# A change to a kernel

A Trainium2 kernel in raw Bass. Each change is traced through the code before it is run; then its result is given, and at the end why.

## The inputs

From the reference program:

~~~python
D_MODEL = 1024
BATCH = 1
SEQ = 512
DEPTH = 2
DEC_BATCH = 8
DEC_SEQ = 1
PAST_LEN = 1024
PAGE_SIZE = 128
N_HEADS = 16
HEAD_DIM = D_MODEL // N_HEADS
N_KV_HEADS = 4
GROUP = N_HEADS // N_KV_HEADS
ROPE_FRACTION = 4
ROPE_THETA = 500000.0
N_IDX_HEADS = 8
IDX_DIM = 64
TOPK_MAX = 256
D_FF = 2816
CONV_W = 3
Q_BLOCK = 128
N_MIXERS = 2
N_A_LAYERS = (DEPTH + 1) // 2
N_B_LAYERS = DEPTH // 2
EPS = 1e-6
FORGET_BIAS_MEAN = 4.0
QKV_COLS = (N_HEADS + 2 * N_KV_HEADS) * HEAD_DIM
IN_A_COLS = QKV_COLS + N_IDX_HEADS * IDX_DIM + IDX_DIM + N_IDX_HEADS
IN_B_COLS = QKV_COLS + N_HEADS
A_SPLITS = (N_HEADS * HEAD_DIM, (N_HEADS + N_KV_HEADS) * HEAD_DIM, QKV_COLS,
            QKV_COLS + N_IDX_HEADS * IDX_DIM, QKV_COLS + N_IDX_HEADS * IDX_DIM + IDX_DIM)
B_SPLITS = (N_HEADS * HEAD_DIM, (N_HEADS + N_KV_HEADS) * HEAD_DIM, QKV_COLS)
kernel_name = 'hybrid_dsa_fox_convffn_adaln_step'
~~~

The reference program's inputs, by name, type and shape:

~~~text
x_prompt: float32 [1, 512, 1024]
x_sample: float32 [8, 1, 1024]
cache_k_a: float32 [1, 80, 128, 4, 64]
cache_v_a: float32 [1, 80, 128, 4, 64]
cache_kidx_a: float32 [1, 80, 128, 64]
cache_k_b: float32 [1, 80, 128, 4, 64]
cache_v_b: float32 [1, 80, 128, 4, 64]
cache_logf_b: float32 [1, 80, 128, 16]
state_conv: float32 [2, 8, 2, 2816]
page_table: int32 [8, 8]
c_prompt: float32 [1, 1024]
c_sample: float32 [8, 1024]
w_ada: float32 [2, 1024, 6144]
b_ada: float32 [2, 6144]
g_mix: float32 [2, 1024]
g_ffn: float32 [2, 1024]
w_in_a: float32 [1, 1024, 2120]
w_o_a: float32 [1, 1024, 1024]
w_in_b: float32 [1, 1024, 1552]
b_f: float32 [1, 16]
w_o_b: float32 [1, 1024, 1024]
w_up: float32 [2, 1024, 5632]
conv_w: float32 [2, 3, 2816]
conv_b: float32 [2, 2816]
w_down: float32 [2, 2816, 1024]
g_final: float32 [1024]
~~~

## The kernel

This version passes the check below. Parts that the changes do not touch are left out, as marked.

~~~python
from contextlib import ExitStack
import numpy as np
import concourse.bass as bass
from concourse import mybir
F32 = mybir.dt.float32
F32R = mybir.dt.float32r
I32 = mybir.dt.int32
ALU = mybir.AluOpType
ACT = mybir.ActivationFunctionType
AX = mybir.AxisListType
ds = bass.ds
P = 128
D = 1024
SEQ = 512
NS = 8
TOK = SEQ + NS
HT = TOK // 2
KC = D // P
NH, NKV, HD = 16, 4, 64
# ... lines 20 to 22 left out
NPG = PAST // PAGE
# ... lines 24 to 32 left out
QT = SEQ // P
# ... lines 34 to 38 left out
NADA = 6 * D // P
# ... lines 40 to 130 left out
def build(nc, I, O):
    with ExitStack() as ctx:
# ... lines 133 to 135 left out
        def S(name):
            if name not in sems:
                sems[name] = ctx.enter_context(nc.semaphore(name))
            return sems[name]
        ps = ctx.enter_context(nc.psum_tensor("ps", [P, 8, 512], F32))
        def pair(p, rows=P, lo=0):
            return ps[lo:lo + rows, 2 * p:2 * p + 2, 0:HT]
# ... lines 143 to 146 left out
        ones = sb("ones", [P, P])
        zeros = sb("zeros", [P, P])
        epsc = sb("epsc", [P, 1])
# ... lines 150 to 153 left out
        xT = sb("xT", [P, KC, TOK])
# ... lines 155 to 169 left out
        sq = sb("sq", [P, 2, TOK])
        rt = sb("rt", [P, TOK])
# ... lines 172 to 176 left out
        A_N = 19900
        arena = sb("arena", [P, A_N])
        at = [0]
# ... lines 180 to 186 left out
        hT = arena[:, A_N - KC * TOK:A_N].rearrange("p (k t) -> p k t", k=KC)
        xload = part(QT * D, 0).rearrange("p (t d) -> p t d", t=QT)
        xsload = part(D)
        cload = part(D)
# ... lines 191 to 242 left out
        at[0] = A_N - KC * TOK
# ... lines 244 to 259 left out
        ytok = part(2 * D, 0).rearrange("p (b d) -> p b d", b=2)
        ysam = part(D)
        def v520(a):
            return a.rearrange("p (a t) -> p a t", a=2)
# ... lines 264 to 274 left out
        def panel_view(s, cols=PC):
            return ring[:, s, :].rearrange("p (k c) -> p k c", c=PC)[:, :, 0:cols]
# ... lines 277 to 286 left out
        def pages_view(s, cols):
            return ring[:, s, 0:NPG * cols].rearrange("p (j c) -> p j c", c=cols)
        class Chain:
            n = 0
            def __init__(self, eng):
                self.eng = eng
            def link(self, ins):
                Chain.n += 1
                ins.then_inc(S("dve_step"), 1)
                self.eng.wait_ge(S("dve_step"), Chain.n)
# ... lines 297 to 303 left out
        def phase_end(eng, me):
            phase_n[me] += 1
            eng.drain().then_inc(S(f"phase_{me}"), 1)
            for e in ENG:
                if e != me:
                    eng.wait_ge(S(f"phase_{e}"), phase_n[me])
        def settle(dve, n=0):
            dve.memset(scrap[0:1, n:n + 1], 0.0)
        def load_panel(sp, sec, i, j, w, k0, nk, c0, cols=PC):
            s = slot_free(sp, sec, i, j)
            src = w.rearrange("(k p) c -> p k c", p=P)[:, k0:k0 + nk, ds(c0, cols)]
            sp.dma_start(panel_view(s, cols)[:, 0:nk, :], src).then_inc(S(f"ring_full{s}"), 16)
        def load_x(eng, t):
            eng.dma_start(xload[:, t, :], I["x_prompt"][0][t * P:t * P + P, :]).then_inc(S(f"in_x{t}"), 16)
# ... lines 318 to 322 left out
        def gather_rows(pool, out, cache, b):
            rows = cache.rearrange("g (u n) c -> (g u) (n c)", n=NPG)
            return pool.indirect_dma_start(out=out, out_offset=None, in_=rows,
# ... lines 326 to 330 left out
        def _(sp):
# ... lines 332 to 346 left out
            for j, (c0, cols) in enumerate(((NH * HD, PC), (NH * HD + PC, PC), (IK0, 72), (IQ0, PC), (IQ0 + PC, PC))):
                load_panel(sp, "head0", 0, j, wa, 0, KC, c0, cols)
# ... lines 349 to 369 left out
                            for x in range(j - 1, j + 1):
                                load_panel(sp, "ada1", i, x, I["w_ada"][1], 0, KC, (i * 4 + (NUP + 2 + x - NADA // 2)) * PC)
                with sp.Fori(0, 2) as i:
                    for j in range(6):
                        load_panel(sp, f"dn{l}", i, j, I["w_down"][l], *GROUPS[j // 2], (i * 2 + j % 2) * PC)
        def split_high(act, sec, i, j, h, nk=HK, cols=PC):
            s, _, full = fill(sec, i, j)
            if h == 0:
                act.wait_ge(S(full_name(sec, s)), full)
            act.wait_ge(S("w_used"), half_no(sec, i, j, h) + 1)
            act.activation(wH[:, h, 0:nk, 0:cols], panel_view(s)[:, HK * h:HK * h + nk, 0:cols], ACT.Copy).then_inc(S("w_hi"), 1)
        def split_low(eng, sec, i, j, h, nk=HK, cols=PC, sem="w_lo"):
            s, _, _ = fill(sec, i, j)
            eng.wait_ge(S("w_hi"), half_no(sec, i, j, h) + 1)
            eng.tensor_tensor(wL[:, h, 0:nk, 0:cols], panel_view(s)[:, HK * h:HK * h + nk, 0:cols],
                              wH[:, h, 0:nk, 0:cols].bitcast(F32), ALU.subtract).then_inc(S(sem), 1)
        def half_ready(pe, sec, i, j, h):
            s, _, _ = fill(sec, i, j)
            pe.wait_ge(S("w_lo"), half_no(sec, i, j, h) + 1)
            if h == 1:
                pe.sem_inc(S(f"ring_free{s}"), 1)
        def mm_tile(pe, h, t, p, k0, nk, first, last, wait=None):
            for kc in range(nk):
                if wait is not None:
                    wait(k0 + kc)
                for n, (w, mov) in enumerate(((wH, hH), (wH, hL), (wL, hH))):
                    for half in range(2):
                        ins = pe.matmul(ps[:, 2 * p + half, 0:HT], w[:, h, kc, t * P:t * P + P],
                                        mov[:, k0 + kc, half * HT:half * HT + HT],
                                        start=(first and kc == 0 and n == 0), stop=(last and kc == nk - 1 and n == 2))
            return ins
        def mm_half(pe, h, pairs, k0, nk, first, last, wait=None, mid=None):
            for t, p in enumerate(pairs):
                ins = mm_tile(pe, h, t, p, k0, nk, first, last, wait if t == 0 else None)
                if t == 0 and mid is not None:
                    ins.then_inc(S(mid), 1)
            ins.then_inc(S("w_used"), 1)
        def mm_panel(pe, sec, i, j, pairs, wait=None):
            for h in range(2):
                half_ready(pe, sec, i, j, h)
                mm_half(pe, h, pairs, HK * h, HK, h == 0, h == 1, wait)
        def ada_panel(pe, sec, i, j, bank):
            s = panel_ready(pe, sec, i, j)
            for kc in range(KC):
                q = 32 * (kc % 4)
                ins = pe.matmul(ps[q:q + 32, bank, 0:PC], cT[:, kc, :], panel_view(s)[:, kc, :], start=(kc < 4), stop=(kc >= 4))
            panel_used(ins, s)
        early_rows = kmore[:, 0:2 * PC].rearrange("p (b c) -> p b c", b=2)
        early_taps = rt[:, 0:FC * NS].rearrange("p (k c) -> p k c", k=FC)
        def ada_turn(pe, n, x, bank, rows=sq):
            pe.wait_ge(S("ad_row"), n + 1)
            for m in range(2):
                c = CC * m
                ins = pe.matmul(ps[:, bank, c:c + CC], rows[:, x % 2, m * P:m * P + P], const[:, K_SUM:K_SUM + CC], start=True, stop=True)
            ins.then_inc(S("ad_turn"), 1)
        def ada_row(act, sec, i, j, x, bank, rows=sq):
            s, before, _ = fill(sec, i, j)
            act.wait_ge(S(f"ring_free{s}"), before + 1)
            act.activation(rows[:, x % 2, 0:PC], ps[:, bank, 0:PC], ACT.Copy).then_inc(S("ad_row"), 1)
        def ada_result(act, n, bank):
            act.wait_ge(S("ad_turn"), n + 1)
            for m in range(2):
                mt, c = n * 2 + m, CC * m
                ins = act.activation(ada[:, ds(mt, 1), :].rearrange("p o c -> p (o c)"), ps[:, bank, c:c + CC], ACT.Identity,
                                     bias=badaT[:, ds(mt, 1)])
            ins.then_inc(S("ad_out"), 1)
        def pe_ada(pe, sec, panels, n0):
            per = len(RING[sec][0])
            for x in range(panels + 1):
                if x < panels:
                    ada_panel(pe, sec, x // per, x % per, x % 4)
                if x >= 1:
                    ada_turn(pe, n0 + x - 1, x - 1, 4 + (x - 1) % 4)
        def act_ada(act, sec, panels, n0):
            per = len(RING[sec][0])
            for x in range(panels + 1):
                if x < panels:
                    if x >= 2:
                        act.wait_ge(S("ad_turn"), n0 + x - 1)
                    ada_row(act, sec, x // per, x % per, x, x % 4)
# ... lines 450 to 455 stand in the diff
            elif n:
                eng.wait_ge(S(f"dn{n // 2 - 1}_free"), 4 + kc + 1)
# ... lines 458 to 466 stand in the diff
        def add_rows(pe, rows, first, last):
            for half in range(2):
                ins = pe.matmul(ps[:, half, 0:HT], ones[:, :], rows[:, half * HT:half * HT + HT], start=first, stop=last)
            return ins
        def summed(n, kc):
            return KC + 2 * (n - 1) + kc - 5 if n else kc + 1
        def act_square(act, n, kc):
            if n == 0 and kc >= 2:
                act.wait_ge(S("rms_sum"), summed(0, kc - 2))
            if n and kc >= 3:
                act.wait_ge(S("rms_acc"), 5 * (n - 1) + kc - 2)
            x_done(act, n, kc)
            out = rt[:, :] if n and kc == 0 else sq[:, kc % 2, :]
            act.activation(out, xT[:, kc, :], ACT.Square).then_inc(S("rms_sq"), 1)
        def act_rms(act, n):
            for kc in range(KC):
                if n in NEXT and kc == KC - 2:
                    for h in range(2):
                        split_high(act, NEXT[n], 0, 0, h)
                act_square(act, n, kc)
            act_root(act, n)
# ... lines 488 to 503 stand in the diff
                    act.wait_ge(S("rms_t"), n * KC + kc + 1)
                    if kc == 0:
                        act.wait_ge(S("rms_mod"), n + 1)
                    act.activation(hT[:, kc, 0:SEQ], hT[:, kc, 0:SEQ], ACT.Identity, bias=shift[:, kc, 0:1], scale=modA[:, kc, 0:1])\
                        .then_inc(S("rms_v"), 1)
                if kc >= 1:
                    act.wait_ge(S("rms_v"), n * KC + kc)
                    act.wait_ge(S("rms_s"), n * KC + kc)
                    act.activation(hH[:, kc - 1, :], hT[:, kc - 1, :], ACT.Copy).then_inc(S("rms_hi"), 1)
        def pool_rms(pool, n):
            for kc in range(1, KC - 2):
                pool.wait_ge(S("rms_sq"), n * KC + kc + 1)
                pool.tensor_tensor(rt[:, :], rt[:, :], sq[:, kc % 2, :], ALU.add).then_inc(S("rms_acc"), 1)
                pool.wait_ge(S("rms_acc"), 5 * (n - 1) + kc)
        def pool_mod(pool, n, shift):
            pool.wait_ge(S("rms_mod"), n + 1)
            for kc in range(KC):
                hs = hT[:, kc, SEQ:TOK]
                pool.wait_ge(S("rms_t"), n * KC + kc + 1)
                in_turn(pool, pool.tensor_tensor(hs, hs, modA[:, kc, 1:CC], ALU.mult))
                pool.tensor_tensor(hs, hs, shift[:, kc, 1:CC], ALU.add).then_inc(S("rms_s"), 1)
        def dve_gain(dve, n, scale, gain):
            dve.scalar_tensor_tensor(out=modA[:, :, :], in0=scale, scalar=1.0, in1=gain.unsqueeze(2).to_broadcast([P, KC, CC]),
                                     op0=ALU.add, op1=ALU.mult).then_inc(S("rms_mod"), 1)
        def dve_mod(dve, n):
            for kc in range(KC + 2):
                if n and kc < KC:
                    normed(dve, n, kc)
                if kc >= 2:
                    dve.wait_ge(S("rms_hi"), n * KC + kc - 1)
                    dve.tensor_tensor(hL[:, kc - 2, :], hT[:, kc - 2, :], hH[:, kc - 2, :].bitcast(F32), ALU.subtract)\
                        .then_inc(S("rms_lo"), 1)
        def split_input(pe, n):
            return lambda kc: pe.wait_ge(S("rms_lo"), n * KC + kc + 1)
        TILES = [[(0, 0, P, "k"), (0, P, P, "k"), (1, 0, P, "v"), (1, P, P, "v"), (2, 0, 72, "ikw"),
                  (3, 0, P, "iq"), (3, P, P, "iq"), (4, 0, P, "iq"), (4, P, P, "iq")],
                 [(0, 0, P, "k"), (0, P, P, "k"), (1, 0, P, "v"), (1, P, P, "v")]]
        def tiles_in(l, pn):
            return sum(1 for tile in TILES[l] if tile[0] == pn)
        def last_in(l, t):
            return t + 1 == len(TILES[l]) or TILES[l][t + 1][1] == 0
        def head_cols(l, pn):
            return 72 if l == 0 and pn == 2 else PC
        def rotates(l, t):
            return l == 0 and TILES[l][t][3] != "v"
        def turned(l, t):
            return TILES[l][t][3] != "iq"
        def copied(l, t):
            return TILES[l][t][3] in ("k", "ikw")
        def upto(test, l, t):
            return sum(1 for u in range(t + 1) if test(l, u))
        def src_of(l, t):
            return (fm if rotates(l, t) else raw)[:, t % 3, :]
        def pe_fdots(pe):
            s = panel_ready(pe, "fg1", 0, 0)
            for k0 in (0, 4):
                for half in range(2):
                    for q in range(4):
                        ins = pe.matmul(ps[32 * q:32 * q + 32, 6 + half, 0:HT], panel_view(s)[:, k0 + q, 0:32],
                                        hT[:, k0 + q, half * HT:half * HT + HT], start=(k0 == 0), stop=(k0 == 4))
            ins.then_inc(S("gate_pe"), 1)
            pe.sem_inc(S(f"ring_free{s}"), 1)
        def pe_fsum(pe):
            pe.wait_ge(S("fg_raw"), 1)
            pick = const[:, K_SUM + NH:K_SUM + 2 * NH]
            for q in range(QT):
                pe.matmul(ps[:, 5, q * NH:q * NH + NH], fgraw[:, q * P:q * P + P], pick, start=True, stop=True)
            pe.matmul(ps[0:NS, 5, QT * NH:QT * NH + NH], fgraw[:, SEQ:TOK], pick, start=True, stop=True).then_inc(S("gate_pe"), 1)
        def pe_past(pe):
            slot, before, _ = fill("logf", 0, 0)
            pe.wait_ge(S(f"ring_free{slot}"), before + 1)
            pe.wait_ge(S("gate_dve"), 1)
            for n in range(NPG):
                ins = pe.transpose(ps[:, 4 + n // 4, (n % 4) * P:(n % 4) * P + P], cs[:, n * P:n * P + P], ident)
            ins.then_inc(S("gate_pe"), 1)
        def pe_cum(pe):
            pe.wait_ge(S("hd1_raw"), 3)
            pe.wait_ge(S("gate_dve"), 2)
            for kb in range(QT):
                ins = pe.matmul(ps[HD:HD + NH, 0, kb * P:SEQ], lf[:, kb, :], const[:, K_TRI + 384:K_TRI + 384 + SEQ - kb * P],
# ... lines 584 to 592 left out
        def act_gate(act):
            z, e = zf.rearrange("p (t h) -> p t h", t=5), zg.rearrange("p (t h) -> p t h", t=5)
            act.wait_ge(S("gate_pe"), 1)
            act.activation(v520(fgraw), pair(3), ACT.Copy).then_inc(S("fg_raw"), 1)
# ... lines 597 to 599 left out
            act.activation(e, e, ACT.Exp, scale=-1.0).then_inc(S("lf_act"), 1)
            act.wait_ge(S("lf_act"), 2)
            act.activation(e, e, ACT.Ln, bias=ones[:, 0:1]).then_inc(S("lf_act"), 1)
        def act_cum(act):
            act.wait_ge(S("gate_pe"), 4)
            for g in range(NKV):
                act.activation(kaug[HD:HD + NH, g, 0:SEQ], ps[HD:HD + NH, 0, :], ACT.Copy, scale=const[HD:HD + NH, K_HG + g:K_HG + g + 1])
# ... lines 607 to 610 left out
        def dve_gate(dve):
# ... lines 612 to 617 left out
            dve.tensor_tensor(z[:, 0:QT, :], ps[:, 5, 0:QT * NH].rearrange("p (t h) -> p t h", t=QT),
                              bfb[:, :].unsqueeze(1).to_broadcast([P, QT, NH]), ALU.add)
            dve.tensor_tensor(zf[0:NS, QT * NH:5 * NH], ps[0:NS, 5, QT * NH:5 * NH], bfb[0:NS, :], ALU.add).then_inc(S("gate_dve"), 1)
# ... lines 621 to 623 left out
            dve.tensor_tensor(lgx[0:NS, :].rearrange("p (b h) -> p b h", h=NH), const[0:NS, K_E16:K_E16 + P].rearrange("p (b h) -> p b h", h=NH),
                              lf[0:NS, QT, :].unsqueeze(1).to_broadcast([NS, NS, NH]), ALU.mult).then_inc(S("gate_dve"), 1)
            dve.wait_ge(S("gate_pe"), 4)
            dve.tensor_copy(ckS[HD:HD + NH, :], ps[HD:HD + NH, 0, :]).then_inc(S("gate_dve"), 1)
        def dve_cum(dve):
# ... lines 629 to 632 left out
            dve.tensor_reduce(lfT[:, PAST:PAST + 1], ps[:, 1, P:P + NS], AX.X, ALU.add).then_inc(S("lf_past"), 1)
            dve.wait_ge(S("lf_past"), 2)
            ch.link(dve.tensor_tensor_scan(cs, lfT, lfT, 0.0, ALU.add, ALU.bypass))
            dve.tensor_scalar(biasS, cs[:, 0:PAST], cs[:, PAST:PAST + 1], -1.0 / SCALE, ALU.subtract, ALU.mult)
        def pe_head(pe, l):
            tag, sec = f"hd{l}", f"head{l}"
            T = TILES[l]
            for t in range(len(T) + 2):
# ... lines 641 to 652 left out
                if 0 <= u < len(T) and rotates(l, u):
# ... lines 654 to 656 left out
                    rows = min(T[u][2], P) if T[u][3] != "ikw" else HD
                    for half in range(2):
                        ins = pe.matmul(ps[0:rows, 4 + half, 0:HT], swap[0:rows, 0:rows],
                                        raw[0:rows, u % 3, half * HT:half * HT + HT], start=True, stop=True)
                    ins.then_inc(S(f"{tag}_rot"), 1)
                u = t - 2
                if 0 <= u < len(T) and turned(l, u):
                    rows = T[u][2]
# ... lines 665 to 670 left out
                    src = src_of(l, u)
                    for q in range(QT):
                        pe.transpose(ps[:, 6, q * P:q * P + rows], src[0:rows, q * P:q * P + P], ident[0:rows, 0:rows])
                    pe.transpose(ps[0:NS, 7, 0:rows], src[0:rows, SEQ:TOK], ident[0:rows, 0:rows]).then_inc(S(f"{tag}_tr"), 1)
# ... lines 675 to 681 left out
        def act_head(act, l):
            tag = f"hd{l}"
            T = TILES[l]
            def tok_major(t):
                rows, kind = T[t][2], T[t][3]
                act.wait_ge(S(f"{tag}_tr"), upto(turned, l, t))
                src = ps[:, 6, :].rearrange("p (q c) -> p q c", q=QT)[:, :, 0:rows]
                big, new, c0 = {"k": (ktok, knew, P * (t % 2)), "v": (Vt, vnew, P * (t % 2)), "ikw": (ikw, ikws, 0)}[kind]
                act.activation(big[:, 0:QT, c0:c0 + rows], src, ACT.Copy)
                act.activation(new[0:NS, c0:c0 + rows], ps[0:NS, 7, 0:rows], ACT.Copy).then_inc(S(f"{tag}_tok"), 1)
            def keep(src, new, name, n, sem):
                act.wait_ge(S(f"{tag}_tok"), n)
                act.dma_start(O[f"{name}_{'ab'[l]}_p"].rearrange("(t p) c -> p t c", p=P), src).then_inc(S(sem), 16)
                act.dma_start(O[f"{name}_{'ab'[l]}_s"], new[0:NS, :]).then_inc(S(sem), 16)
            sec = f"head{l}"
            for t in range(len(T) + 2):
                if t < len(T):
                    pn, m0, rows, _ = T[t]
# ... lines 700 to 712 left out
                    act.activation(v520(raw[0:rows, t % 3, :]), pair(t % 2, rows), ACT.Copy).then_inc(S(f"{tag}_raw"), 1)
# ... lines 714 to 736 left out
        def dve_head(dve, l):
            tag = f"hd{l}"
            T = TILES[l]
            ch = Chain(dve)
            for t in range(len(T)):
# ... lines 742 to 747 left out
                rows = HD if T[t][3] == "ikw" else P
# ... lines 749 to 751 left out
                dve.tensor_tensor(sq[0:rows, 0, :], raw[0:rows, t % 3, :], const[0:rows, K_COS:K_COS + TOK], ALU.mult)
                dve.wait_ge(S(f"{tag}_rot"), upto(rotates, l, t))
                ch.link(dve.tensor_tensor(v520(sq[0:rows, 1, :]), pair(2, rows), v520(const[0:rows, K_SIN:K_SIN + TOK]), ALU.mult))
# ... lines 755 to 760 left out
                out = iqN[:, t - 5, :] if T[t][3] == "iq" else fm[0:rows, t % 3, :]
                dve.tensor_tensor(out, sq[0:rows, 0, :], sq[0:rows, 1, :], ALU.add).then_inc(S(f"{tag}_fm"), 1)
# ... lines 763 to 774 left out
        def pool_head(pool, l):
            tag = f"hd{l}"
            T = TILES[l]
            for t in range(len(T)):
# ... lines 779 to 784 left out
                src, kind = src_of(l, t), T[t][3]
                if kind == "k":
                    in_turn(pool, pool.tensor_copy(kaug[0:HD, 2 * t, :], src[0:HD, :]))
                    in_turn(pool, pool.tensor_copy(kaug[0:HD, 2 * t + 1, :], src[HD:P, :]))
                    ins = pool.tensor_copy(knT[:, t, :], src[:, SEQ:TOK])
                else:
                    in_turn(pool, pool.tensor_copy(ikT[0:HD, :], src[0:HD, :]))
                    ins = pool.tensor_copy(ikT[HD:P, :], src[0:HD, :])
# ... lines 793 to 906 left out
        def dve_score(dve):
            ch = Chain(dve)
            dve.tensor_tensor(iwx[0:NS, :].rearrange("p (b h) -> p b h", h=NIH), const[0:NS, K_E8:K_E8 + 64].rearrange("p (b h) -> p b h", h=NIH),
                              ikws[0:NS, HD:72].unsqueeze(1).to_broadcast([NS, NS, NIH]), ALU.mult).then_inc(S("sk_iwx"), 1)
            for u in range(3 * NIH):
# ... lines 912 to 915 left out
                if h == 0:
                    ins = dve.tensor_scalar(sc[:, qt - 1, 0:w], x, iw, None, ALU.mult)
                else:
                    ins = dve.scalar_tensor_tensor(out=sc[:, qt - 1, 0:w], in0=x, scalar=iw, in1=sc[:, qt - 1, 0:w], op0=ALU.mult, op1=ALU.add)
                ins.then_inc(S("sc_acc"), 1)
                dve.wait_ge(S("sc_acc"), u + 1)
                if h == NIH - 1:
                    ch.link(dve.tensor_tensor(sc[:, qt - 1, 0:w], sc[:, qt - 1, 0:w], const[:, K_CAU + SEQ - w:K_CAU + SEQ], ALU.add))
        def dve_topk(dve):
            ch = Chain(dve)
            dve.tensor_copy(maskP[:, 0, 0:P], const[:, K_CAU + SEQ - P:K_CAU + SEQ])
            for qt in range(1, QT):
# ... lines 928 to 932 left out
                dve.tensor_scalar(maskP[:, qt, 0:w], sc[:, qt - 1, 0:w], 0.5 * TAKEN, NEG, ALU.is_gt, ALU.mult)
# ... lines 934 to 1030 left out
        def act_raw(act, l, i, n, t):
# ... lines 1032 to 1036 left out
            act.activation(v520(raw2[:, t, :]), pair(QPAIR), ACT.Copy).then_inc(S("at_raw"), 1)
# ... lines 1038 to 1040 left out
        def to_qst(eng, copy, l, n, t):
            eng.wait_ge(S("at_s"), n * NU + 1)
            eng.wait_ge(S("at_qall"), n + 1)
            copy(qst[0:HD, 2 * t, :], raw2[0:HD, t, :])
            copy(qst[0:HD, 2 * t + 1, :], raw2[HD:P, t, :]).then_inc(S("at_q"), 1)
        def act_attn(act, l):
# ... lines 1047 to 1053 left out
            def units(n, nxt):
                for u in range(NU + 2):
                    if u < NU:
# ... lines 1057 to 1060 left out
                        act.activation(Pr[:, u % 2, 0:w], Sm[:, u % 2, 0:w], ACT.Exp, bias=nm[:, u:u + 1],
# ... lines 1062 to 1089 left out
        def dve_attn(dve, l):
            n0 = l * NKV
            def rope(n, t):
                dve.wait_ge(S("at_raw"), n * 2 + (t + 1))
                dve.tensor_tensor(sq[:, 0, :], raw2[:, t, :], const[:, K_COS:K_COS + TOK], ALU.mult).then_inc(S("at_rp"), 1)
                dve.wait_ge(S("at_rot"), n * 2 + (t + 1))
                dve.tensor_tensor(v520(sq[:, 1, :]), pair(QPAIR), v520(const[:, K_SIN:K_SIN + TOK]), ALU.mult).then_inc(S("at_pair"), 1)
                dve.wait_ge(S("at_rp"), n * 2 + (t + 1))
                dve.wait_ge(S("at_pair"), n * 2 + (t + 2))
                dve.tensor_tensor(raw2[:, t, :], sq[:, 0, :], sq[:, 1, :], ALU.add).then_inc(S("at_rope"), 1)
# ... lines 1100 to 1104 left out
            def outputs(g, n, qt):
                dve.wait_ge(S("at_o"), n * NU + (qt * GR + GR))
                dve.reciprocal(rl[:, qt * GR:qt * GR + GR], lsum[:, qt * GR:qt * GR + GR]).then_inc(S("at_rl"), 1)
                dve.wait_ge(S("at_rl"), n * QT + (qt + 1))
                dve.tensor_tensor(On[:, qt % 2, :].rearrange("p (h d) -> p h d", h=GR),
                                  ps[:, 4, 0:PC].rearrange("p (h d) -> p h d", h=GR),
                                  rl[:, qt * GR:qt * GR + GR].unsqueeze(2).to_broadcast([P, GR, HD]), ALU.mult)\
# ... lines 1112 to 1116 left out
            def units(g, n, nxt):
                for u in range(NU + 4):
# ... lines 1119 to 1121 left out
                    if u < NU:
# ... lines 1123 to 1129 left out
                        dve.tensor_tensor_reduce(Sm[:, u % 2, 0:w], ps[:, u % 2, 0:w], mask, SCALE, -3e38, ALU.add, ALU.max, mx[:, u:u + 1])\
                            .then_inc(S("at_sm"), 1)
                        dve.wait_ge(S("at_sm"), n * NU + (u + 1))
                        if l == 0:
                            dve.tensor_scalar(nm[:, u:u + 1], mx[:, u:u + 1], -1.0, None, ALU.mult).then_inc(S("at_nm"), 1)
                        else:
                            c = cq[:, qt, ds(g * GR + hh, 1)]
                            dve.tensor_tensor(mx[:, u:u + 1], mx[:, u:u + 1], c, ALU.add).then_inc(S("at_mc"), 1)
# ... lines 1138 to 1165 left out
            if l == 0:
                assert 4 * NU == 2 * NSEL_S // 8
                dve.wait_ge(S("tk_step"), 1 + 4 * NU)
                dve.tensor_scalar(scs[0:NS, :], scs[0:NS, :], 0.5 * TAKEN, NEG, ALU.is_gt, ALU.mult)
# ... lines 1170 to 1255 left out
        def keys(eng, copy, l, m):
            eng.wait_ge(S("sp_kbt"), m + 1 + 16 * l)
            eng.wait_ge(S("sp_qkb"), m // 4 + 1 + 4 * l)
            copy(vmore[:, m % 4 * 512:m % 4 * 512 + 512], ps[:, KB_BANKS[m % 6], :]).then_inc(S(f"sp_kb{m % 2}"), 1)
        def act_samp(act, l):
# ... lines 1261 to 1265 left out
            act.activation(Pb.rearrange("p (a c) -> p a c", a=2), ps[:, 4:6, :], ACT.Exp, bias=ssm[:, 2:3], scale=SCALE,
                           accum_out=ssm[:, 3:4]).then_inc(S("sp_e"), 1)
            act.activation(ssm[:, 4:5], ssm[:, 0:1], ACT.Exp, bias=ssm[:, 2:3], scale=SCALE).then_inc(S("sp_e"), 1)
# ... lines 1269 to 1282 left out
        def o_low(dve, l, n, cols):
            k = slice(0, KC) if n == 2 else slice(HK * n, HK * n + HK)
            dve.wait_ge(S("o_hi"), 3 * l + n + 1)
            dve.tensor_tensor(hL[:, k, cols], OT[:, k, cols], hH[:, k, cols].bitcast(F32), ALU.subtract).then_inc(S("o_lo"), 1)
        def dve_samp(dve, l):
# ... lines 1288 to 1291 left out
            ch.link(dve.tensor_tensor_reduce(ssm[:, 8:16], ps[:, 6, 0:NS], diag16, 1.0, 0.0, ALU.mult, ALU.add, ssm[:, 0:1]))
            if l == 0:
                ch.link(dve.tensor_tensor(ssm[:, 0:1], ssm[:, 0:1], ps[:, 6, 16:17], ALU.add))
            ch.link(dve.tensor_reduce(ssm[:, 1:2], ps[:, 4:6, :], AX.XY, ALU.max))
            ch.link(dve.tensor_tensor(ssm[:, 1:2], ssm[:, 1:2], ssm[:, 0:1], ALU.max))
            dve.tensor_scalar(ssm[:, 2:3], ssm[:, 1:2], -SCALE, None, ALU.mult).then_inc(S("sp_nm"), 1)
            dve.wait_ge(S("sp_e"), 2 + 2 * l)
            dve.tensor_scalar(pnx, diag16, ssm[:, 4:5], None, ALU.mult).then_inc(S("sp_pb"), 1)
            dve.wait_ge(S("sp_ptr"), 1 + 2 * l)
            dve.tensor_copy(PTs[:, 4:8, :].rearrange("p j c -> p (j c)"), ps[:, 1, :]).then_inc(S("sp_pts"), 1)
            ch.link(dve.tensor_tensor(ssm[:, 3:4], ssm[:, 3:4], ssm[:, 4:5], ALU.add))
            ch.link(dve.reciprocal(ssm[:, 5:6], ssm[:, 3:4]))
            dve.tensor_tensor(ssm[:, 6:7], ssm[:, 5:6], const[:, K_LOW:K_LOW + 1], ALU.mult)
            ch.link(dve.tensor_tensor(ssm[:, 7:8], ssm[:, 5:6], const[:, K_UPP:K_UPP + 1], ALU.mult))
# ... lines 1306 to 1308 left out
            ch.link(dve.tensor_scalar(ovs, ps[:, 7, 0:PC], ssm[:, 6:7], None, ALU.mult))
            dve.scalar_tensor_tensor(out=ovs, in0=ps[:, 7, PC:2 * PC], scalar=ssm[:, 7:8], in1=ovs, op0=ALU.mult, op1=ALU.add)\
# ... lines 1311 to 1319 left out
        def residual(dve, ch, l, chunk, m, p, gate=None):
            row, x = ada[:, l * NADA + chunk * KC + m, :], xT[:, m, :]
            dve.scalar_tensor_tensor(out=x[:, 0:HT], in0=ps[:, 2 * p, 0:HT], scalar=row[:, 0:1], in1=x[:, 0:HT], op0=ALU.mult, op1=ALU.add)
            dve.scalar_tensor_tensor(out=x[:, HT:SEQ], in0=ps[:, 2 * p + 1, 0:SEQ - HT], scalar=row[:, 0:1], in1=x[:, HT:SEQ],
                                     op0=ALU.mult, op1=ALU.add)
            ch(dve.tensor_tensor(tmp8[:, :], ps[:, 2 * p + 1, SEQ - HT:HT], row[:, 1:CC], ALU.mult))
            return dve.tensor_tensor(x[:, SEQ:TOK], x[:, SEQ:TOK], tmp8[:, :], ALU.add)
# ... lines 1327 to 1390 left out
        def act_up(act, l):
            tag = f"up{l}"
            def out(f, t):
# ... lines 1394 to 1397 left out
                act.activation(v520(aS[:, t, 2:2 + TOK]), pair(2 * t), ACT.Copy).then_inc(S("up_afree"), 1)
                act.wait_ge(S("up_afree"), f + (l * FC + 3))
                cw = cwT[:, fr, :].rearrange("p o c -> p (o c)")
                act.activation(cvA[:, t, 0:SEQ], aS[:, t, 0:SEQ], ACT.Identity, scale=cw[:, 20 * l + 16:20 * l + 17],
                               bias=cw[:, 20 * l + 19:20 * l + 20]).then_inc(S("up_c1"), 1)
# ... lines 1403 to 1434 left out
        def dve_up(dve, l):
            tag = f"up{l}"
            def conv(f, t):
# ... lines 1438 to 1441 left out
                dve.scalar_tensor_tensor(out=cvA[:, t, 0:SEQ], in0=aS[:, t, 1:SEQ + 1], scalar=w1, in1=cvA[:, t, 0:SEQ],
                                         op0=ALU.mult, op1=ALU.add).then_inc(S("up_c2"), 1)
                dve.scalar_tensor_tensor(out=cvA[:, t, SEQ:TOK], in0=aS[:, t, SEQ + 2:TOK + 2], scalar=w2,
                                         in1=cs0[:, l, fr, :].rearrange("p o c -> p (o c)"), op0=ALU.mult, op1=ALU.add)
                dve.wait_ge(S("up_c2"), l * FC + f + 1)
                dve.scalar_tensor_tensor(out=cvA[:, t, 0:SEQ], in0=aS[:, t, 2:SEQ + 2], scalar=w2, in1=cvA[:, t, 0:SEQ],
                                         op0=ALU.mult, op1=ALU.add).then_inc(S("up_c3"), 1)
            def gates(done, k):
                dve.wait_ge(S("w_used"), done)
                for t in range(2):
                    f = k * 2 + t
                    dve.wait_ge(S("up_silu"), l * FC + f + 1)
                    dve.tensor_tensor(v520(gT[:, ds(f, 1), :].rearrange("p o t -> p (o t)")), pair(2 * t + 1), v520(cvA[:, t, :]), ALU.mult)\
# ... lines 1455 to 1542 left out
        def dve_taps(dve, ch):
            dve.wait_ge(S("pr_cwe"), 2)
            for l in range(DEPTH):
# ... lines 1546 to 1550 left out
                ch.link(dve.tensor_tensor(cs0[:, l, :, :], st0, tap(16), ALU.mult))
                ch.link(dve.tensor_tensor(u, st1, tap(17), ALU.mult))
                ch.link(dve.tensor_tensor(cs0[:, l, :, :], cs0[:, l, :, :], u, ALU.add))
                ch.link(dve.tensor_tensor(cs0[:, l, :, :], cs0[:, l, :, :], tap(19), ALU.add))
        FIN_GROUPS = 2 * QT + 2
        @block.tensor
        def _(pe):
# ... lines 1558 to 1575 left out
            for x in range(9):
                for kc in (2 * x, 2 * x + 1):
                    if kc < KC:
                        pe_row(pe, 0, kc)
# ... lines 1580 to 1594 left out
            for l in range(DEPTH):
                if l == 1:
                    pe.wait_ge(S("rms_rt"), 3)
# ... lines 1598 to 1613 left out
            for n in range(FIN_GROUPS):
# ... lines 1615 to 1617 left out
                for k in range(4):
                    if t < QT:
                        ins = pe.transpose(ps[:, n % 4, k * P:k * P + P], hT[:, 4 * half + k, t * P:t * P + P], ident)
                    else:
                        ins = pe.transpose(ps[0:NS, n % 4, k * P:k * P + P], hT[:, 4 * half + k, SEQ:TOK], ident)
# ... lines 1623 to 1625 left out
        def _(act):
# ... lines 1627 to 1640 left out
            for n in range(2 * QT):
                t, h = n // 2, n % 2
                act.wait_ge(S("pr_x"), n + 1)
                act.activation(xT[:, 4 * h:4 * h + 4, t * P:t * P + P], ps[:, 6 + h, :].rearrange("p (k c) -> p k c", k=4), ACT.Copy).then_inc(S("pr_xe"), 1)
            act.wait_ge(S("pr_x"), 2 * QT + 1)
            act.activation(xT[:, :, SEQ:TOK], ps[:, 4, 208:272].rearrange("p (k c) -> p k c", k=KC), ACT.Copy).then_inc(S("pr_xe"), 1)
# ... lines 1647 to 1689 left out
            for kc in range(KC):
                act.wait_ge(S("rms_t"), 4 * KC + kc + 1)
                act.activation(hT[:, kc, :], hT[:, kc, :], ACT.Identity, scale=vT[:, 32 + kc:33 + kc])
# ... lines 1693 to 1712 left out
        def _(dve):
            ch = Chain(dve)
            dve.memset(epsc[:, :], EPS)
            dve.memset(ones[:, :], 1.0)
# ... lines 1717 to 1721 left out
            dve.tensor_scalar(idx[:, :], ps[:, 4, 272:272 + NS], 16.0, const[:, K_B16:K_B16 + 1], ALU.mult, ALU.add)
# ... lines 1723 to 1759 left out
        def _(pool):
# ... lines 1761 to 1763 left out
            for l in range(DEPTH):
                base = l * NADA
                if l == 1:
                    pool.wait_ge(S("rms_ri"), 3)
# ... lines 1768 to 1834 left out
_OUTS = [("y_p", (SEQ, D), (1, SEQ, D)), ("y_s", (NS, D), (NS, 1, D)),
# ... lines 1836 to 1847 left out
    arrays, I, O = {}, {}, {}
# ... lines 1849 to 1851 left out
        I[name] = nc.dram_tensor(f"in_{name}", a.shape, mybir.dt.from_np(a.dtype), kind="ExternalInput").ap()
# ... lines 1853 to 1865 left out
~~~

## The check

Each version is built for the chip and then run in the instruction-level simulator with its race detector on. The run must end, and the outputs must be finite and agree with the reference within bounds. A version can fail by a data race, a semaphore race, a deadlock, NaN or inf, wrong values, a read of memory that it has not written, or a refusal by the build. The simulator fills memory that was never written with NaN and refuses most reads of bytes that still belong to an earlier tile. The race detector takes semaphore waits and drains, with what follows from them, as order. Queue order serves between TensorE's matmuls and transposes, except in the row-tile case below; on another engine it does not order a compute instruction's write after an earlier compute instruction's read, whatever the distance. It also counts as data races, when nothing orders them, two engines on one PSUM bank and 32-partition quadrant, reads included; two matmuls from different row tiles of one tiling mode into one bank and quadrant; and two Pool instructions in which different Q7 cores both read or both write the same 16 partitions, the cores being counted from each operand's start partition. A wait on an engine's compute instruction covers its earlier compute instructions. Most reads of SBUF or PSUM bytes last written under another tensor's name are refused, padding included.

## Change 1, to the kernel above

~~~diff
--- before.py
+++ after.py
@@ -450,6 +450,7 @@
                 if x >= 1:
                     ada_result(act, n0 + x - 1, 4 + (x - 1) % 4)
         NEXT = {1: "up0h", 2: "head1", 3: "up1h"}
+        FOLD = TOK // 4
         def x_done(eng, n, kc):
             if n % 2 == 1:
                 eng.wait_ge(S(f"o{n // 2}_res"), kc + 1)
@@ -458,9 +459,23 @@
         def pe_rms(pe, n):
             x_done(pe, n, 4)
             pe.wait_ge(S("rms_acc"), 5 * n)
-            add_rows(pe, rt, True, False)
+            add = fold_rows if n in NEXT else add_rows
+            add(pe, rt, True, False)
             for kc in range(KC - 2, KC):
-                pe_row(pe, n, kc)
+                pe.wait_ge(S("rms_sq"), n * KC + kc + 1)
+                add(pe, sq[:, kc % 2, :], False, kc == KC - 1).then_inc(S("rms_sum"), 1)
+            if n in NEXT:
+                pe_unfold(pe, n)
+        def fold_rows(pe, rows, first, last):
+            for g in range(4):
+                ins = pe.matmul(ps[32 * g:32 * g + 32, 0, 0:FOLD], ones[:, 0:32], rows[:, FOLD * g:FOLD * g + FOLD], start=first, stop=last)
+            return ins
+        def pe_unfold(pe, n):
+            pe.wait_ge(S("rms_ri"), n + 1)
+            for g in range(4):
+                ins = pe.matmul(ps[:, 6 + g // 2, g % 2 * FOLD:g % 2 * FOLD + FOLD], ones[32 * g:32 * g + 1, :], rt[32 * g:32 * g + 1, 0:FOLD],
+                                start=True, stop=True)
+            ins.then_inc(S("rms_row"), 1)
         def pe_row(pe, n, kc):
             pe.wait_ge(S("rms_sq"), n * KC + kc + 1)
             add_rows(pe, sq[:, kc % 2, :], kc == 0, kc == KC - 1).then_inc(S("rms_sum"), 1)
@@ -488,16 +503,21 @@
         def act_root(act, n):
             act.activation(scrap2[0:1, :], epsc[0:1, :], ACT.Sqrt)
             act.wait_ge(S("rms_sum"), summed(n, KC - 1))
-            act.activation(v520(rt[:, :]), pair(0), ACT.Sqrt, bias=epsc[:, 0:1], scale=1.0 / D).then_inc(S("rms_rt"), 1)
+            out, src = (rt[:, 0:FOLD], ps[:, 0, 0:FOLD]) if n in NEXT else (v520(rt[:, :]), pair(0))
+            act.activation(out, src, ACT.Sqrt, bias=epsc[:, 0:1], scale=1.0 / D).then_inc(S("rms_rt"), 1)
         def dve_rms(dve, n):
             if n in NEXT:
                 for h in range(2):
                     split_low(dve, NEXT[n], 0, 0, h)
             dve.wait_ge(S("rms_rt"), n + 1)
-            dve.reciprocal(rt[:, :], rt[:, :]).then_inc(S("rms_ri"), 1)
+            cols = FOLD if n in NEXT else TOK
+            dve.reciprocal(rt[:, 0:cols], rt[:, 0:cols]).then_inc(S("rms_ri"), 1)
             dve.wait_ge(S("rms_ri"), n + 1)
+            if n in NEXT:
+                dve.wait_ge(S("rms_row"), n)
         def normed(eng, n, kc):
-            eng.tensor_tensor(hT[:, kc, :], xT[:, kc, :], rt[:, :], ALU.mult).then_inc(S("rms_t"), 1)
+            row = pair(3) if n in NEXT else v520(rt[:, :])
+            eng.tensor_tensor(v520(hT[:, kc, :]), v520(xT[:, kc, :]), row, ALU.mult).then_inc(S("rms_t"), 1)
         def act_mod(act, n, shift):
             for kc in range(KC + 1):
                 if kc < KC:
~~~

### Trace

1. The diff, in order.
- `FOLD = TOK // 4` gives 130; `NEXT` has the keys 1, 2 and 3.
- `pe_rms` picks `fold_rows` for n in `NEXT`, inlines the `pe_row` wait and increment of `rms_sum`, and then calls `pe_unfold`.
- `fold_rows` writes `ps[32g:32g+32, 0, 0:130]` from `ones[:, 0:32]` and 130 columns of `rows`.
- `pe_unfold` waits on `rms_ri`, reads `ones` and `rt` at partition 32g, writes banks 6 and 7, and increments the new semaphore `rms_row`.
- `act_root` reads bank 0 over 130 columns and writes `rt[:, 0:130]`.
- `dve_rms` narrows the reciprocal and waits on `rms_row`.
- `normed` takes its row from `pair(3)` in PSUM for n in `NEXT`.

2. `pe_rms` counts. For n=1, PE waits `rms_acc` >= 5, adds `rt`, then takes kc=6 and kc=7. The waits are `rms_sq` >= 15 and >= 16. The increments of `rms_sum` take it from 8 (all of n=0) to 10. `summed(1, 7)` is 8 + 0 + 7 - 5 = 10. For n=2 the value is 12 and for n=3 it is 14, with two increments each. For n=4 `add_rows` stays, and 16 is reached. The inlined `start` is False for kc=6 and 7, and `stop` is True at kc=7, as `pe_row` computed them. The counts agree.

3. `fold_rows` shapes. K is 128 and M is 32. The output starts at partition 0, 32, 64 or 96, so the four matmuls sit in four column tiles with a full-height row tile. Do the `start=True` flags clear one another in bank 0? The Trainium skill, in its PSUM page, makes the zero region the bank times the quadrants written. Group g touches only quadrant g, so the three adds (`rt`, `sq[:, 0]`, `sq[:, 1]`) accumulate separately in each quadrant. Different column tiles may also use one bank together. Every row of quadrant g then holds the sums of columns 130g to 130g+129, and all 128 partitions of `ps[:, 0, 0:130]` are written before they are read.

4. `act_root` for n=1. ScalarE waits `rms_sum` >= 10. That increment sits on the g=3 matmul of kc=7, and a wait on it covers the earlier PE instructions, including the PE read of full `rt`. The overwrite of `rt[:, 0:130]` is therefore ordered after that read. Source and destination are both [128, 130] fp32. The square root of the folded sum is placed in partitions 32g to 32g+31. This hunk is sound.

5. `dve_rms` for n=1. DVE waits `rms_rt` >= 2, reciprocates `rt[:, 0:130]`, increments `rms_ri` to 2, and waits `rms_row` >= 1. PE waits `rms_ri` >= 2 and increments `rms_row` to 1. For n=2 and n=3 the pairs are (3, 2) and (4, 3). Each wait has exactly one matching increment. Could a cycle form through `split_low`? It comes before the reciprocal and needs `w_hi` from ScalarE, which issues `split_high` ahead of the kc=6 square. PE must already have passed `rms_sq` >= 16 to reach `pe_unfold`, so those splits were issued before PE needs DVE. No new cycle appears in the printed lines.

6. Values of `pe_unfold`. The stationary operand is `ones[32g:32g+1, :]`, so K=1 and M=128. The moving operand is `rt[32g:32g+1, 0:130]`. The output is:
- g=0: bank 6, columns 0:130
- g=1: bank 6, columns 130:260
- g=2: bank 7, columns 0:130
- g=3: bank 7, columns 130:260

`pair(3)` is `ps[:, 6:8, 0:260]`, so token 130g+c lands in its place. Does the second `start=True` in bank 6 damage the first result? `first_mm` clears bits and not data, and nothing accumulates afterwards, so the values survive that flag.

7. Row tiles of `pe_unfold`. Which rows of the array does each matmul use? The Trainium skill's TensorE page takes the row position from where the operands start in SBUF, at 0, 32, 64 or 96. With one contraction row, g=0 sits in the row tile at 0 and g=1 in the one at 32. All four have the same form, one contraction row by 128 columns, so they belong to one tiling mode. Each output covers partitions 0 to 127, hence all four quadrants of its bank. So g=0 and g=1 are different row tiles writing bank 6 in the same quadrants, and g=2 and g=3 do the same in bank 7.

8. Does anything order g=0 before g=1? The body of the loop is one `pe.matmul` with no increment and no wait; the only increment is `ins.then_inc(S("rms_row"), 1)` after g=3, and the only wait is `rms_ri` before g=0. Queue order serves between TensorE's matmuls and transposes except across row tiles of one tiling mode in one bank and quadrant, which is exactly this case. Disjoint columns do not help: the PSUM page of the Trainium skill reports that two writes from different row tiles of one mode into one bank and quadrant raise a collision, and places the synchronisation on software. The pair g=0, g=1 is therefore an unordered bank conflict, met at the first fold, n=1. It repeats at g=2, g=3 and again for n=2 and n=3.

9. Step 3 compared with this. `fold_rows` shares bank 0 but keeps one full-height row tile and separates the quadrants by column. `pe_unfold` has the opposite arrangement: separate row tiles and shared quadrants. The safety of the first does not carry over to the second.

10. `normed`. `v520(hT[:, kc, :])` and `v520(xT[:, kc, :])` are [128, 2, 260], matching `pair(3)`. DVE takes one PSUM input and one from SBUF, which is legal. `dve_mod` calls it for n>0 after the `rms_row` wait. Whether banks 6 and 7 have been drained by their previous users before n=1 depends partly on left-out lines, and no verdict rests on that.

11. Weighing. The values and semaphore counts come out right, and no operand is plainly illegal. The row-tile conflict within bank 6 has no ordering on any schedule and is reached at the first `pe_unfold`. The forecast is a data race of the PSUM bank kind, between the g=0 and g=1 matmuls.

Verdict before the run: it fails with a data race (chance of passing: 6 in 100).

### Result

The version failed with a data race.

~~~text
PsumBankConflict: PSUM bank conflict (core 0): PE WRITE(ps) and the earlier PE WRITE(ps) both use PSUM bank 6, partitions 0-31, and nothing orders them: the earlier instruction is PE instruction #2428 and engine PE is only synchronized with PE instructions through #2427. PSUM collision: two Tensor Engine matmuls from different row tiles (stationary operands at SBUF partitions 0 and 32, tiling mode 32x128) write the same PSUM bank quadrant (partitions 0-127 and 0-127) without ordering. The PE array runs different row tiles of one tiling mode concurrently; on trn2 this is NRT error 1004 (PSUM_COLLISION) at 4 or more fp32 columns per matmul and silently wrong sums at 1-2 columns.
Prior Instruction I-3024 :  PE Matmult wait:S[rms_ri]>=2 out=[dt.float32@ps_set+3072:[[4096, 128], [1, 130]]] in=[dt.float32@rt_set:[[520, 1], [1, 130]], dt.float32@ones_set:[[128, 1], [1, 128]]] start_tensor_calc=True stop_tensor_calc=True tile_size=(32, 128) tile_position=(0, 0) 
Current Instruction I-3025 :  PE Matmult out=[dt.float32@ps_set+3202:[[4096, 128], [1, 130]]] in=[dt.float32@rt_set+16640:[[520, 1], [1, 130]], dt.float32@ones_set+4096:[[128, 1], [1, 128]]] start_tensor_calc=True stop_tensor_calc=True tile_size=(32, 128) tile_position=(32, 0) 
~~~

## Trying a fix

Steps 7 and 8 found this fault. PE #2428 is the g=0 matmul of `pe_unfold` at n=1 (`rms_ri` >= 2, row tile 0). The current write is g=1, row tile 32, offset 3202, 130 columns further into bank 6. Each matmul needs a wait on its predecessor's completion, which also covers bank 7.

~~~diff
--- before.py
+++ after.py
@@ -476,5 +476,6 @@
                 ins = pe.matmul(ps[:, 6 + g // 2, g % 2 * FOLD:g % 2 * FOLD + FOLD], ones[32 * g:32 * g + 1, :], rt[32 * g:32 * g + 1, 0:FOLD],
                                 start=True, stop=True)
-            ins.then_inc(S("rms_row"), 1)
+                ins.then_inc(S("rms_row"), 1)
+                pe.wait_ge(S("rms_row"), 4 * (n - 1) + g + 1)
         def pe_row(pe, n, kc):
             pe.wait_ge(S("rms_sq"), n * KC + kc + 1)
@@ -515,5 +516,5 @@
             dve.wait_ge(S("rms_ri"), n + 1)
             if n in NEXT:
-                dve.wait_ge(S("rms_row"), n)
+                dve.wait_ge(S("rms_row"), 4 * n)
         def normed(eng, n, kc):
             row = pair(3) if n in NEXT else v520(rt[:, :])
~~~

Each matmul now completes before PE issues the next, so no two row tiles meet in bank 6 or 7. `rms_row` reaches 4, 8 and 12, and the DVE waits match. No later increment can run ahead of a PE wait, and none of the four depends on DVE after `rms_ri`, so no cycle appears. The remaining risk is `normed` reading banks 6 and 7 through kc=7 while a left-out part of PE may already reuse them. Passing is likelier than not. Chance of passing: 77 in 100.

The patched version passed the check.

The pass confirms that the waits order both pairs, and that the reuse of banks 6 and 7, a guess at left-out lines in the forecast, raised nothing; the version was not run on a chip. It is a cure with more order than needed. "Each matmul needs a wait on its predecessor's completion" is false of g=2, which writes another bank than g=1. The overlap of g=1 with g=2 is given up, and the wait after g=3 separates no pair here.

## Why change 1 failed

The deciding rule is in the message and in the PSUM page that step 8 names: different row tiles of one tiling mode may not write one bank and quadrant together, and disjoint columns do not help. Before the change `add_rows` used the full-height `ones[:, :]`, one row tile, so queue order served, and `normed` read its row from `rt`.

A chip would be harmed: the page measured error 1004 at 4 or more fp32 columns per matmul, and these have 130.

The trace in hindsight. The forecast of a data race was right. Step 8 decided it, resting on the row tiles worked out in step 7. The `rms_sum` values 10, 12, 14 and 16 recount correctly, and so do the `rms_row` pairs of the failing version. Step 10 left the earlier users of banks 6 and 7 open, on left-out lines; the patched version writes the same two banks under the same `rms_ri` wait, and the check accepted it. It also keeps `fold_rows`, which step 3 cleared, and the rewritten `normed`.

To carry over. When a change issues matmuls whose operands start at different 32-partition offsets with a short contraction, list the row tile, bank and output quadrants of each. Any two from different row tiles of one tiling mode that share a bank and quadrant need a semaphore wait or a drain to order them, even on disjoint columns.
